# A change to a kernel

A Trainium2 kernel in raw Bass. Each change is traced through the code before it is run; then its result is given, and at the end why.

## The inputs

From the reference program:

~~~python
D_MODEL = 1024
BATCH = 1
SEQ = 512
DEPTH = 1
DEC_BATCH = 8
DEC_SEQ = 4
PAST_LEN = 2048
PAGE_SIZE = 128
EPS = 1e-6
N_MEM = 256
POOL_WINDOWS = (2, 4, 8, 16)
POOL_GROUP = 128
POOL_WIDTH = POOL_GROUP * len(POOL_WINDOWS)
POOL_HIST = max(POOL_WINDOWS) - 1
MLA_HEADS = 8
Q_LORA = 384
KV_LORA = 256
QK_NOPE = 64
QK_ROPE = 32
V_HEAD = 64
ROPE_BASE = 10000.0
ATTN_BLOCK = 128
X_HEADS = 4
X_HEAD_DIM = 128
X_WIDTH = X_HEADS * X_HEAD_DIM
N_BRANCH = 3
SPLITS = (POOL_WIDTH, Q_LORA, KV_LORA, QK_ROPE, X_WIDTH)
IN_WIDTH = sum(SPLITS) + N_BRANCH * D_MODEL
PEER_HEADS = 8
N_KEYS = 128
N_EXPERTS = N_KEYS * N_KEYS
PEER_QDIM = 256
PEER_HALF = PEER_QDIM // 2
PEER_TOPK = 16
PEER_CHUNK = 128
kernel_name = 'pool_mla_memory_peer_hybrid_step'
~~~

The reference program's inputs, by name, type and shape:

~~~text
x_prompt: float32 [1, 512, 1024]
x_sample: float32 [8, 4, 1024]
cache_kv_latent: float32 [1, 160, 128, 256]
cache_k_rope: float32 [1, 160, 128, 32]
state_pool: float32 [1, 8, 15, 512]
cache_mem_k: float32 [1, 8, 256, 4, 128]
cache_mem_v: float32 [1, 8, 256, 4, 128]
page_table: int32 [8, 16]
mem_prompt: float32 [1, 256, 1024]
attn_norm: float32 [1, 1024]
w_in: float32 [1, 1024, 4768]
q_norm: float32 [1, 384]
kv_norm: float32 [1, 256]
w_q_up: float32 [1, 384, 8, 96]
w_uk: float32 [1, 256, 8, 64]
w_uv: float32 [1, 256, 8, 64]
w_pool_grp: float32 [1, 4, 128, 128]
pool_scale: float32 [1, 512]
mem_norm: float32 [1, 1024]
w_mem_k: float32 [1, 1024, 4, 128]
w_mem_v: float32 [1, 1024, 4, 128]
w_pool_out: float32 [1, 512, 1024]
w_mla_out: float32 [1, 512, 1024]
w_x_out: float32 [1, 512, 1024]
w_o: float32 [1, 1024, 1024]
ffn_norm: float32 [1, 1024]
w_peer_q: float32 [1, 1024, 8, 256]
peer_k1: float32 [1, 128, 128]
peer_k2: float32 [1, 128, 128]
peer_u: float32 [1, 16384, 1024]
peer_v: float32 [1, 16384, 1024]
final_norm: float32 [1024]
~~~

## The kernel

This version passes the check below. Parts that the changes do not touch are left out, as marked.

~~~python
from contextlib import ExitStack
import concourse.bass as bass
from concourse import mybir
from concourse.bass import DynSlice, IndirectOffsetOnAxis
ALU = mybir.AluOpType
ACT = mybir.ActivationFunctionType
F32 = mybir.dt.float32
U32 = mybir.dt.uint32
AX_X = mybir.AxisListType.X
P = 128
D = 1024
DK = D // P
EPS = 1e-6
NS = 32
NB = 8
TS = 4
SEQ = 512
NT = NS + SEQ
HALF = NT // 2
TILES = 1 + SEQ // P
# ... lines 21 to 23 left out
H = 8
NOPE, ROPE, VD = 64, 32, 64
# ... lines 26 to 29 left out
PGRP = 4
LATW = KL + ROPE
OFF_U, OFF_CQ, OFF_CKV, OFF_KR, OFF_QX, OFF_G = 0, 512, 896, 1152, 1184, 1696
EH, NKEY, TOPK = 8, 128, 16
# ... lines 34 to 40 stand in the diff
MEM_SCALE = float(XD) ** -0.5
def rows(t):
    return NS if t == 0 else P
def cols(t):
    return slice(0, NS) if t == 0 else slice(NS + (t - 1) * P, NS + t * P)
def slot(t):
    return (t - 1) % TILES
# ... lines 48 to 77 left out
def hybrid_step(nc, x_prompt, x_sample, cache_lat, cache_kr, state_pool, cache_mk, cache_mv, page_table,
# ... lines 79 to 82 left out
    with ExitStack() as ctx:
        sem = lambda name: ctx.enter_context(nc.semaphore(name))
        ARENA = 207 * 1024
        arena = ctx.enter_context(nc.sbuf_tensor("arena", [P, ARENA // 4], F32))
        bank = ctx.enter_context(nc.psum_tensor("bank", [P, 8, 512], F32))
        def at(kb, shape, dt=F32):
            n = 1
            for s in shape:
                n *= s
            a = int(kb * 256)
            assert a == kb * 256 and a + n <= ARENA // 4, (kb, shape)
            v = arena[:, a:a + n]
            if dt != F32:
                v = v.bitcast(dt)
            if len(shape) > 1:
                names = "abcd"[:len(shape)]
                v = v.rearrange(f"p ({' '.join(names)}) -> p {' '.join(names)}",
                                **{n: s for n, s in zip(names, shape)})
            return v
# ... lines 102 to 113 left out
        std = at(4.0625, [16])
        rstd = at(4.125, [16])
        pagetab = at(4.25, [P], mybir.dt.int32)
        gkv = at(4.75, [KL])
        gfin = at(6, [D])
        gffn = at(10, [D])
# ... lines 120 to 177 left out
        prbT = at(176, [2, 4, P])
        otm = at(180, [2, 512])
        wmg = at(62.5, [2, 3, 12, P])
        mgT = at(98.5, [DK, NT])
# ... lines 182 to 225 stand in the diff
        sqrt_done, xs_done, xT_mm, xT_ev = map(sem, ("sqrt_done", "xs_done", "xT_mm", "xT_ev"))
        ld_ring = [sem(f"ld_ring{i}") for i in range(WRING)]
        st_mm, st_ev = sem("st_mm"), sem("st_ev")
        rstd_read, q_sqrt, q_norm_done, kr_done, c_mm, c_ev_d, c_ev_a = map(
            sem, ("rstd_read", "q_sqrt", "q_norm_done", "kr_done", "c_mm", "c_ev_d", "c_ev_a"))
        qu_mm, qu_ev, qu_rope, qt_mm, qt_ev = map(sem, ("qu_mm", "qu_ev", "qu_rope", "qt_mm", "qt_ev"))
        hi_mm, hi_ev, uo_mm, uo_ev, pool_d, pool_mm, pool_ev = map(
            sem, ("hi_mm", "hi_ev", "uo_mm", "uo_ev", "pool_d", "pool_mm", "pool_ev"))
        ld_pool = sem("ld_pool")
        uk_mm, uk_ev, ql_mm, ql_ev = map(sem, ("uk_mm", "uk_ev", "ql_mm", "ql_ev"))
        ld_page = [sem(f"ld_page{i}") for i in range(8)]
        pt_mm, pt_ev, pt_ed, ps_mm, ps_ev, ps_max, ps_exp, pp_mm, pp_ev, pv_free, pv_mm, pv_ev, po_mm, po_ev = map(
            sem, ("pt_mm", "pt_ev", "pt_ed", "ps_mm", "ps_ev", "ps_max", "ps_exp", "pp_mm", "pp_ev", "pv_free",
                  "pv_mm", "pv_ev", "po_mm", "po_ev"))
        so_mm, so_ev, sot_mm, sot_ev = map(sem, ("so_mm", "so_ev", "sot_mm", "sot_ev"))
        ld_sm0 = 16 * PGRP * NB // 2
        (mt_mm, mt_ev, ms_mm, ms_max, ms_exp, mp_mm, mp_ev, mo_mm, mo_ev, mx_mm, mx_ev) = map(
            sem, ("mt_mm", "mt_ev", "ms_mm", "ms_max", "ms_exp", "mp_mm", "mp_ev", "mo_mm", "mo_ev",
                  "mx_mm", "mx_ev"))
        kv_mm, kv_ev, krk_done = sem("kv_mm"), sem("kv_ev"), sem("krk_done")
        (at_mm, at_max, at_exp, at_tm, at_te, at_pv, at_oe, at_xm, at_xe) = map(
            sem, ("at_mm", "at_max", "at_exp", "at_tm", "at_te", "at_pv", "at_oe", "at_xm", "at_xe"))
        ld_mg = [sem(f"ld_mg{i}") for i in range(2)]
        mg_mm, mg_sig, mg_ev = sem("mg_mm"), sem("mg_sig"), sem("mg_ev")
# ... lines 250 to 256 stand in the diff
        v_in = [sem(f"v_in{i}") for i in range(RING)]
        (tk_gap, tk_exp, id_next, id_a, id_b, g_b, gelu_done, w_done, diag_done, u_free, v_free,
         acc_free, h_a, h_b) = map(sem, (
            "tk_gap", "tk_exp", "id_next", "id_a", "id_b", "g_b", "gelu_done", "w_done", "diag_done",
            "u_free", "v_free", "acc_free", "h_a", "h_b"))
        f_sqrt, f_out = sem("f_sqrt"), sem("f_out")
        st_y = [sem("st_y0"), sem("st_y1")]
        stored, st_lat, st_pool = sem("stored"), sem("st_lat"), sem("st_pool")
        dve_chain, act_chain = sem("dve_chain"), sem("act_chain")
        carrier = sem("carrier")
        block = ctx.enter_context(nc.Block())
        @block.sync
        def _(sp):
            n_store = 0
            def store(dst, src):
                nonlocal n_store
                n_store += 1
                sp.dma_start(dst, src).then_inc(stored, 16)
            def load_x(i):
                if i >= 3:
                    sp.wait_ge(xT_mm, 2 * (i - 2))
                dst = xin[:, i % 3]
                if i == 0:
                    sp.dma_start(dst[0:NS], x_sample.rearrange("b t d -> (b t) d")).then_inc(ld_x[0], 16)
                elif i < TILES:
                    sp.dma_start(dst, x_prompt[0, (i - 1) * P:i * P]).then_inc(ld_x[i % 3], 16)
# ... lines 283 to 285 left out
            def load_stream(j):
# ... lines 287 to 290 left out
                if what in ("qkv", "u", "qx"):
                    c += {"qkv": OFF_CQ, "u": OFF_U, "qx": OFF_QX}[what]
                    src = w_in[0][:, c:c + w]
                else:
                    src = (w_mem_k if what == "mk" else w_mem_v)[0].rearrange("d h e -> d (h e)")[:, c:c + w]
                sp.dma_start(wring[:, j % WRING, :, 0:w], src.rearrange("(k p) n -> p k n", p=P)).then_inc(
# ... lines 297 to 308 left out
            sp.dma_start(causal[:], c_causal).then_inc(ld_gain, 16)
            sp.dma_start(smask[0:NS], c_smask).then_inc(ld_gain, 16)
            sp.dma_start(trig[:], c_trig).then_inc(ld_gain, 16)
            sp.dma_start(cntfix[:], c_cnt).then_inc(ld_gain, 16)
            sp.dma_start(iota16[:], c_iota).then_inc(ld_gain, 16)
            sp.dma_start(gq[:], q_norm[0].rearrange("(k p) -> p k", p=P), allow_slow_non_contiguous=True).then_inc(ld_gain, 16)
# ... lines 315 to 321 stand in the diff
            sp.dma_start(wqup[:], w_q_up[0].rearrange("(k p) h e -> p k (h e)", p=P)).then_inc(ld_w, 16)
            sp.dma_start(wuk[:], w_uk[0].rearrange("(k p) h e -> p k (h e)", p=P)).then_inc(ld_w, 16)
            sp.dma_start(wuv[:], w_uv[0].rearrange("(k p) h e -> p k (h e)", p=P)).then_inc(ld_w, 16)
# ... lines 325 to 327 left out
            for k, dst in enumerate((mk_p, mv_p)):
                store(dst[0, 0].rearrange("(m p) h e -> p m (h e)", p=P), mkv[:, k])
            sp.wait_ge(q_norm_done, 10)
            sp.wait_ge(kr_done, 1)
            for dst, src in ((lat_s[0].rearrange("b t c -> (b t) c"), cqkv[0:NS, 0, QL:QL + KL]),
# ... lines 333 to 335 left out
                sp.dma_start(dst, src).then_inc(st_lat, 16)
# ... lines 337 to 344 left out
            def load_group(b, g):
                s = (b % 2) * 4 + g
                if b >= 2:
                    sp.wait_ge(pv_free, 4 * (b - 2) + g + 1)
                for k in range(PGRP):
                    n = b * PAGES + g * PGRP + k
# ... lines 351 to 357 stand in the diff
            sp.wait_ge(pv_mm, NB)
            for b in range(NB):
                if b >= 3:
                    sp.wait_ge(mo_mm, b - 2)
                    sp.wait_ge(mt_mm, 2 * (b - 2))
                for k, src in enumerate((cache_mk, cache_mv)):
                    sp.dma_start(smem[:, b % 3, k], src[0, b].rearrange("(m p) h e -> p m (h e)", p=P)).then_inc(
# ... lines 365 to 381 left out
            sp.dma_start(wo[:], w_o[0].rearrange("(k p) n -> p k n", p=P)).then_inc(ld_wo, 16)
            sp.dma_start(hall[0:NS, slot(0)], x_sample.rearrange("b t d -> (b t) d")).then_inc(ld_wo, 16)
            sp.dma_start(hall[:, 0:TILES - 1], x_prompt[0].rearrange("(t p) d -> p t d", p=P)).then_inc(ld_wo, 16)
            for f in range(2, DK):
                load_merge(f)
            sp.wait_ge(mg_mm, 3 * DK)
# ... lines 388 to 397 stand in the diff
                dst = y_s.rearrange("b t d -> (b t) d") if t == 0 else y_p[0, (t - 1) * P:t * P]
                sp.dma_start(dst, outb[0:rows(t), n % 2]).then_inc(st_y[n % 2], 16)
            sp.wait_ge(st_y[0], 48)
# ... lines 401 to 405 left out
        def _(pool):
            pool.memset(ss[:], 1.0).then_inc(zeroed, 1)
            pool.memset(cqkv[:, 0], 0.0).then_inc(zeroed, 1)
            pool.memset(krp[:], 0.0).then_inc(zeroed, 1)
            pool.memset(uP[:, :, 0:HIST], 0.0).then_inc(zeroed, 1)
            pool.memset(eps[:], EPS).then_inc(zeroed, 1)
            pool.memset(spare[:, 0:1], 0.0).then_inc(u_free, RING)
            pool.memset(spare[:, 1:2], 0.0).then_inc(v_free, 16)
            pool.memset(spare[:, 2:3], 0.0).then_inc(acc_free, 2)
            pool.wait_ge(ld_gain, 16 * 11)
            pool.wait_ge(pool_d, PG)
            pool.wait_ge(qt_mm, 2 * TILES)
            for b in range(NB):
                for g in range(4):
                    s = (b % 2) * 4 + g
                    if b >= 2:
                        pool.wait_ge(pv_free, 4 * (b - 2) + g + 1)
                    for k in range(PGRP):
                        n = b * PAGES + g * PGRP + k
                        page = pool.value_load(pagetab[0:1, n:n + 1], min_val=0, max_val=cache_kr.shape[1] - 1)
                        pool.dma_start(pages[:, s, k, KL:LATW],
                                       cache_kr[0][DynSlice(page, 1)].rearrange("a p c -> (a p) c")).then_inc(
                            u_in[s], 16)
            def gather(ring, land, k, table, ix):
                pool.sem_inc(carrier, 1)
                pool.indirect_dma_start(out=ring[:, k % RING], out_offset=None, in_=table[0],
                                        in_offset=IndirectOffsetOnAxis(ap=ix, axis=0)).then_inc(land[k % RING], 16)
            pool.wait_ge(id_next, 1)
            for k in range(16):
                pool.wait_ge(u_free, k + 1)
                gather(uring, u_in, k, peer_u, idN[:, k:k + 1])
            def half_1(it):
                pool.wait_ge(id_a, it + 1)
                for k in range(16):
                    pool.wait_ge(u_free, it * 32 + (16 + k + 1))
                    gather(uring, u_in, k, peer_u, idA[:, 16 + k:17 + k])
                    pool.wait_ge(v_free, it * 32 + (k + 1 + VCRED))
                    gather(vring, v_in, k, peer_v, idA[:, k:k + 1])
            def half_2(it, last):
                pool.wait_ge(id_b, it + 1)
                if not last:
                    pool.wait_ge(id_next, it + 2)
                for k in range(16):
                    if not last:
                        pool.wait_ge(u_free, it * 32 + (32 + k + 1))
# ... lines 451 to 466 stand in the diff
            half_2(ITS - 1, True)
        @block.tensor
        def _(pe):
            def turn(dst, src, n):
                return pe.transpose(dst, src, eye[0:n, 0:n])
            def sum_k(dst, lhs, rhs, n):
                for k in range(n):
                    last = pe.matmul(dst, lhs(k), rhs(k), start=(k == 0), stop=(k == n - 1))
                return last
# ... lines 476 to 573 left out
            for n in range(2 * PG):
                g, half = n // 2, n % 2
# ... lines 576 to 606 left out
            def page_scores(b, g):
# ... lines 608 to 614 left out
                dst = bank[0:NS, 3 + m % 2, 0:w]
# ... lines 616 to 754 left out
            def att_scores(u):
# ... lines 756 to 758 left out
                dst = bank[:, u % 3, 0:L]
# ... lines 760 to 763 left out
            def att_turn(u):
                L = ATT[u][3]
# ... lines 766 to 804 left out
            for n in range(3 * DK):
# ... lines 806 to 810 left out
                src = (pyT, moT, xoT)[i]
                for half in range(2):
                    span = slice(half * HALF, (half + 1) * HALF)
                    sum_k(bank[:, 4 * (n % 2) + half, 0:HALF], lambda k: wmg[:, f % 2, i, k],
                          lambda k: xnT[:, k, span], DK)
                for half in range(2):
                    span = slice(half * HALF, (half + 1) * HALF)
                    last = sum_k(bank[:, 4 * (n % 2) + 2 + half, 0:HALF], lambda k: wmg[:, f % 2, i, 8 + k],
                                 lambda k: src[:, k, span], 4)
# ... lines 820 to 880 stand in the diff
        def _(act):
            chain = 0
            def link(ins):
                nonlocal chain
                chain += 1
                ins.then_inc(act_chain, 1)
                act.wait_ge(act_chain, chain)
            def copy(dst, src, scale=1.0):
                return act.activation(dst, src, ACT.Copy, scale=scale)
            def root_mean(r, col, src, width):
                link(act.activation(junk[0:r, 0:width], src, ACT.Square, accum_out=ss[0:r, col:col + 1]))
                return act.activation(std[0:r, col:col + 1], ss[0:r, col:col + 1], ACT.Sqrt, scale=1.0 / width,
                                      bias=eps[0:r])
            act.wait_ge(zeroed, 5)
            def squares(i):
                act.wait_ge(ld_x[i % 3], 16 * (i // 3 + 1))
                r = NS if i == 0 else P
                root_mean(r, i, xin[0:r, i % 3], D).then_inc(sqrt_done, 1)
# ... lines 899 to 972 left out
            for c in range(2):
                src = bank[:, 4].rearrange("p (h c b t) -> p c b h t", h=H, c=2, b=NB)[:, c]
# ... lines 975 to 1031 left out
            for n in range(14):
                act.wait_ge(kv_mm, n + 1)
                if n < 2:
                    dst, r = mkT[:, 2 * n:2 * n + 2].rearrange("p a b -> p (a b)"), P
                elif n < 10:
                    dst, r = kT[0:NOPE, n - 2], NOPE
                else:
                    dst, r = vtm[:, n - 10], P
                copy(dst, bank[0:r, n % 8]).then_inc(kv_ev, 1)
            for u in range(len(ATT) + 5):
# ... lines 1042 to 1049 left out
                if 1 <= u <= len(ATT):
                    L = ATT[u - 1][3]
# ... lines 1052 to 1054 left out
                    copy(prbT[:, (u - 1) % 2, 0:L // P].rearrange("p a b -> p (a b)"),
                         bank[:, 3 + (u - 1) % 2, 0:L]).then_inc(at_te, 1)
                for g, (kind, q, _, end) in enumerate(GROUPS):
                    if u - 4 == end + 1:
                        act.wait_ge(at_xm, g + 1)
                        dst = moT if kind == "mla" else xoT
                        copy(dst[:, :, cols(q + 1)], bank[:, 7].rearrange("p (c n) -> p c n", c=4)).then_inc(at_xe, 1)
            for n in range(3 * DK):
                act.wait_ge(mg_mm, n + 1)
                if n >= 2:
# ... lines 1065 to 1097 stand in the diff
                act.activation(gexp[:], top[:], ACT.Exp).then_inc(tk_exp, 1)
            def diagonals(it, b, last_step=False):
                act.wait_ge(w_done, it * 2 + (b + 1))
                for k in range(16):
                    act.wait_ge(v_free, it * 32 + (16 * b + k + 1))
                    act.sem_inc(carrier, 1)
                    act.activation(diag[:, k], ident[:, 1 if last_step else 0], ACT.Copy,
# ... lines 1105 to 1137 stand in the diff
            diagonals(last, 0, True)
            act.wait_ge(u_free, last * 32 + (RING + 32))
            act.activation(act_g[:], act_a[:], ACT.Gelu).then_inc(gelu_done, 1)
            diagonals(last, 1, True)
            for n in range(TILES):
                t = (n + 1) % TILES
                act.wait_ge(acc_free, 2 * ITS + (2 if t == 0 else 0))
                if n >= 1:
                    act.wait_ge(f_out, n)
                root_mean(rows(t), 0, hall[0:rows(t), slot(t)], D).then_inc(f_sqrt, 1)
        @block.vector
        def _(dve):
            chain = 0
            def link(ins):
                nonlocal chain
                chain += 1
                ins.then_inc(dve_chain, 1)
                dve.wait_ge(dve_chain, chain)
            tt, ts, stt = dve.tensor_tensor, dve.tensor_scalar, dve.scalar_tensor_tensor
            dve.wait_ge(zeroed, 5)
            dve.wait_ge(ld_const, 48)
            def scale_x(i):
# ... lines 1160 to 1162 left out
                ts(xin[0:r, i % 3], xin[0:r, i % 3], rstd[0:r, i:i + 1], None, ALU.mult).then_inc(xs_done, 1)
            def out_x(i):
                r = NS if i == 0 else P
                for c in range(2):
                    n = 2 * i + c
                    dve.wait_ge(xT_mm, n + 1)
                    src = bank[:, n % 4].rearrange("p (k r) -> p k r", k=4)[:, :, 0:r]
                    g = (gattn if i < TILES else gmem)[:, 4 * c:4 * c + 4].unsqueeze(2).to_broadcast([P, 4, r])
                    dst = xnT[:, 4 * c:4 * c + 4, cols(i)] if i < TILES else \
                        mnT[:, 4 * c:4 * c + 4, (i - TILES) * P:(i - TILES + 1) * P]
                    tt(dst, src, g, ALU.mult).then_inc(xT_ev, 1)
            for i in range(8):
                if i < 7:
                    scale_x(i)
                if i >= 1:
                    out_x(i - 1)
            dve.wait_ge(ld_gain, 16 * 11)
            for t in range(TILES):
                r = rows(t)
                dve.wait_ge(q_sqrt, 2 * t + 1)
                dve.reciprocal(rstd[0:r, 0:1], std[0:r, 0:1]).then_inc(rstd_read, 1)
                dve.wait_ge(rstd_read, 2 * t + 1)
                ts(cqkv[0:r, t, 0:QL], cqkv[0:r, t, 0:QL], rstd[0:r, 0:1], None, ALU.mult).then_inc(q_norm_done, 1)
                dve.wait_ge(q_sqrt, 2 * t + 2)
                dve.reciprocal(rstd[0:r, 1:2], std[0:r, 0:1]).then_inc(rstd_read, 1)
                dve.wait_ge(rstd_read, 2 * t + 2)
                stt(cqkv[0:r, t, QL:QL + KL], cqkv[0:r, t, QL:QL + KL], rstd[0:r, 1:2], gkv[0:r], ALU.mult,
                    ALU.mult).then_inc(q_norm_done, 1)
            def rope(dst, src, cos, sin, ta, tb):
                half = ROPE // 2
                x1, x2 = src[..., 0:half], src[..., half:ROPE]
# ... lines 1194 to 1201 left out
            for t in range(TILES):
                r = rows(t)
                dve.wait_ge(c_mm, 2 * t + 1)
                src = bank[:, 2 * (t % 2), 0:3 * P].rearrange("p (k r) -> p k r", k=3)[:, :, 0:r]
                tt(qnT[:, :, cols(t)], src, gq.unsqueeze(2).to_broadcast([P, 3, r]), ALU.mult).then_inc(c_ev_d, 1)
# ... lines 1207 to 1304 left out
            for u in range(len(ATT) + 3):
                if u < len(ATT):
# ... lines 1307 to 1312 left out
                    ts(nmax[:, u:u + 1], nmax0[:, u:u + 1], -(MLA_SCALE if kind == "mla" else MEM_SCALE), None,
                       ALU.mult).then_inc(at_max, 1)
                for g, (kind, q, first, end) in enumerate(GROUPS):
                    if u - 3 == end:
# ... lines 1317 to 1322 left out
                        tt(otm[:, g % 2].rearrange("p (h e) -> p h e", h=n),
                           bank[:, 5 + g % 2].rearrange("p (h e) -> p h e", h=n),
                           rinv[:, first:end + 1].unsqueeze(2).to_broadcast([P, n, 512 // n]), ALU.mult).then_inc(at_oe, 1)
            for n in range(3 * DK):
# ... lines 1327 to 1329 left out
                out = mgT[:, f].rearrange("p (a b) -> p a b", a=2)
                if i == 0:
                    if f == 0:
                        dve.wait_ge(st_lat, 16 * 4)
                    tt(out, sig[:, n % 2], bank[:, b:b + 2, 0:HALF], ALU.mult).then_inc(mg_ev, 1)
                    dve.wait_ge(mg_ev, n + 1)
                else:
                    link(tt(mtmp[:], sig[:, n % 2], bank[:, b:b + 2, 0:HALF], ALU.mult))
                    tt(out, out, mtmp[:], ALU.add).then_inc(mg_ev, 1)
                    dve.wait_ge(mg_ev, n + 1)
# ... lines 1340 to 1363 stand in the diff
                step(dve.max(values[:, 0:8], source))
                step(dve.max_index(indices[:, 0:8], values[:, 0:8], source))
                step(dve.match_replace(source, values[:, 0:8], source, NEG))
                step(dve.max(values[:, 8:16], source))
                step(dve.max_index(indices[:, 8:16], values[:, 8:16], source))
            def pick_sides(at_step):
                step(dve.tensor_copy(sc.rearrange("p a b -> p (a b)"),
                                     scores[:, DynSlice(at_step, 1)].rearrange("p x a b -> p (x a b)")))
                for q in range(4):
                    top16(val[:, q], vix[:, q], sc[:, q])
                step(dve.tensor_copy(vixf[:], vix[:]))
            def pick_pairs(n):
# ... lines 1376 to 1380 left out
                tt(top[:], top0[:], top0[:, :, 0:1].to_broadcast([P, 2, 16]), ALU.subtract).then_inc(tk_gap, 1)
# ... lines 1382 to 1385 left out
                for side, pos, dst in ((0, selaf, e1), (1, selbf, e2)):
                    step(tt(onehot[:], pos.rearrange("p a b -> p (a b)").unsqueeze(2).to_broadcast([P, 32, 16]),
                            iota16.unsqueeze(1).to_broadcast([P, 32, 16]), ALU.is_equal))
                    for h in range(2):
                        part = onehot[:, 16 * h:16 * h + 16]
# ... lines 1391 to 1393 left out
                stt(idN[:].rearrange("p (a b) -> p a b", a=2), e1[:], float(NKEY), e2[:], ALU.mult, ALU.add).then_inc(id_next, 1)
# ... lines 1395 to 1399 left out
            def products(land0, h, ready, n, k0=0, k1=16):
                if k0 == 0:
                    dve.wait_ge(ready, n)
                for k in range(k0, k1):
                    dve.wait_ge(u_in[k % RING], land0 + U0 + 16 * (k // RING + 1))
                    dve.tensor_tensor_reduce(uring[:, k % RING], uring[:, k % RING], h[:], 1.0, 0.0, ALU.mult, ALU.add,
                                             act_a[:, k:k + 1]).then_inc(u_free, 1)
            def weights(n, diags, gates):
# ... lines 1408 to 1410 left out
                tt(wts[:], act_g[:], gates, ALU.mult).then_inc(w_done, 1)
            def add_sum(it, b):
                dve.wait_ge(v_free, it * 32 + 16 * (b + 2))
                dve.wait_ge(acc_free, it * 2 + (b + 2))
                if isinstance(it, int):
                    y = hall[:, it % 4 if it < ITS - 1 else slot(0)]
                else:
                    y = hall[:, DynSlice(it % 4, 1)].rearrange("p a d -> p (a d)")
                tt(y, y, bank[:, 2 * b:2 * b + 2].rearrange("p a b -> p (a b)"), ALU.add).then_inc(acc_free, 1)
# ... lines 1420 to 1439 stand in the diff
                add_sum(it, 0)
                dve.wait_ge(w_done, it * 2 + 2)
                hand_over(0)
                products(it * 64 + 64, hA, h_a, it + 2)
                weights(it * 2 + 3, it * 32 + 32, gN[:, 0:16])
# ... lines 1445 to 1451 stand in the diff
            products(last * 64 + 32, hB, h_b, last + 1)
            dve.wait_ge(g_b, last + 1)
            weights(last * 2 + 2, last * 32 + 16, gB[:])
            def final(n):
                t = (n + 1) % TILES
                r = rows(t)
                dve.wait_ge(f_sqrt, n + 1)
                link(dve.reciprocal(rstd[0:r, 8 + n % 2:9 + n % 2], std[0:r, 0:1]))
                if n >= 2:
# ... lines 1461 to 1466 stand in the diff
            add_sum(last, 1)
            final(TILES - 1)
_INS = ["x_prompt", "x_sample", "cache_kv_latent", "cache_k_rope", "state_pool", "cache_mem_k", "cache_mem_v",
        "page_table", "mem_prompt", "attn_norm", "w_in", "q_norm", "kv_norm", "w_q_up", "w_uk", "w_uv",
        "w_pool_grp", "pool_scale", "mem_norm", "w_mem_k", "w_mem_v", "w_pool_out", "w_mla_out", "w_x_out",
        "w_o", "ffn_norm", "w_peer_q", "peer_k1", "peer_k2", "peer_u", "peer_v", "final_norm"]
_OUTS = [(1, SEQ, D), (NB, TS, D), (1, 1, SEQ, KL), (1, 1, SEQ, ROPE), (1, 1, HIST, 512),
# ... lines 1474 to 1516 left out
~~~

## The check

Each version is built for the chip and then run in the instruction-level simulator with its race detector on. The run must end, and the outputs must be finite and agree with the reference within bounds. A version can fail by a data race, a semaphore race, a deadlock, NaN or inf, wrong values, a read of memory that it has not written, or a refusal by the build. The simulator fills memory that was never written with NaN and refuses most reads of bytes that still belong to an earlier tile. The race detector takes semaphore waits and drains, with what follows from them, as order. Queue order serves between TensorE's matmuls and transposes, except in the row-tile case below; on another engine it does not order a compute instruction's write after an earlier compute instruction's read, whatever the distance. It also counts as data races, when nothing orders them, two engines on one PSUM bank and 32-partition quadrant, reads included; two matmuls from different row tiles of one tiling mode into one bank and quadrant; and two Pool instructions in which different Q7 cores both read or both write the same 16 partitions, the cores being counted from each operand's start partition. A wait on an engine's compute instruction covers its earlier compute instructions. Most reads of SBUF or PSUM bytes last written under another tensor's name are refused, padding included.

## Change 1, to the kernel above

~~~diff
--- before.py
+++ after.py
@@ -34,7 +34,9 @@
 ITS = 17
 RING = 8
 VCRED = 16 - RING
-PICK_AT, GELU_AT = 9, 14
+Q_LOADS = [0, 1, 2, 3] + list(range(16))
+EARLY = 4
+Q_STEPS = 6
 PICK_ROW = 10
 NEG = -3.0e38
 MLA_SCALE = float(QD) ** -0.5
@@ -182,44 +184,44 @@
         sig = at(115.5, [2, 2, HALF])
         mtmp = at(119.75, [2, HALF])
         wo = at(122, [DK, D])
-        hall = at(154, [TILES, D])
-        hn = at(174, [TILES, D])
+        hall = at(167, [TILES, D])
+        hn = at(187, [TILES, D])
         hnT = at(20, [DK, NT])
-        wpq = at(37, [4, DK, P])
-        qp = at(53, [2, NT])
-        keysT = at(57.5, [2, P])
-        keys = at(58.5, [2, P])
-        scores = at(60, [ITS, 4, NKEY])
-        uring = at(98.5, [RING, D])
-        vring = at(20, [RING, D])
-        hA, hB = at(131, [D]), at(135, [D])
-        diag = at(139, [16, P])
-        sc = at(147, [4, NKEY])
-        cand = at(149, [2, 256])
-        onehot = at(151, [32, 16])
-        val = at(153, [4, 16])
-        vix = at(153.25, [4, 16], U32)
-        vixf = at(153.5, [4, 16])
-        top, top0 = at(153.75, [2, 16]), at(153.875, [2, 16])
-        sel = at(195, [2, 16], U32)
-        sela = at(195.125, [2, 16], U32)
-        selb = at(195.25, [2, 16], U32)
-        selaf = at(195.375, [2, 16])
-        selbf = at(195.5, [2, 16])
-        e1 = at(195.625, [2, 16])
-        e2 = at(195.75, [2, 16])
-        gexp = at(195.875, [2, 16])
-        gs2 = at(196, [8])
-        gr2 = at(196.125, [8])
-        idN = at(196.25, [32], U32)
-        idA = at(196.375, [32], U32)
-        idB = at(196.5, [16], U32)
-        gN = at(196.625, [32])
-        gB = at(196.75, [16])
-        act_a = at(196.875, [16])
-        act_g = at(197, [16])
-        wts = at(197.125, [16])
-        outb = at(98.5, [2, D])
+        wpq = at(37, [2, DK, P])
+        qp = at(45, [2, NT])
+        keysT = at(49.25, [2, P])
+        keys = at(50.25, [2, P])
+        scores = at(93, [ITS, 4, NKEY])
+        uring = at(61, [RING, D])
+        vring = at(127, [RING, D])
+        hA, hB = at(6, [D]), at(14, [D])
+        diag = at(159, [16, P])
+        sc = at(54.5, [4, NKEY])
+        cand = at(56.5, [2, 256])
+        onehot = at(58.5, [32, 16])
+        val = at(51.25, [4, 16])
+        vix = at(51.5, [4, 16], U32)
+        vixf = at(51.75, [4, 16])
+        top, top0 = at(52.0, [2, 16]), at(52.125, [2, 16])
+        sel = at(52.25, [2, 16], U32)
+        sela = at(52.375, [2, 16], U32)
+        selb = at(52.5, [2, 16], U32)
+        selaf = at(52.625, [2, 16])
+        selbf = at(52.75, [2, 16])
+        e1 = at(52.875, [2, 16])
+        e2 = at(53.0, [2, 16])
+        gexp = at(53.125, [2, 16])
+        gs2 = at(53.25, [8])
+        gr2 = at(53.375, [8])
+        idN = at(53.5, [32], U32)
+        idA = at(53.625, [32], U32)
+        idB = at(53.75, [16], U32)
+        gN = at(53.875, [32])
+        gB = at(54.0, [16])
+        act_a = at(54.125, [16])
+        act_g = at(54.25, [16])
+        wts = at(54.375, [16])
+        outb = at(61, [2, D])
         ld_const, ld_gain, ld_w, ld_state = sem("ld_const"), sem("ld_gain"), sem("ld_w"), sem("ld_state")
         zeroed = sem("zeroed")
         ld_x = [sem(f"ld_x{i}") for i in range(3)]
@@ -250,7 +252,7 @@
         ld_wo, wo_mm, wo_ev = sem("ld_wo"), sem("wo_mm"), sem("wo_ev")
         hn_rep, h_sqrt, h_norm, hT_mm, hT_ev = map(sem, ("hn_rep", "h_sqrt", "h_norm", "hT_mm", "hT_ev"))
         ld_keys, key_mm, key_ev = sem("ld_keys"), sem("key_mm"), sem("key_ev")
-        ld_pq = [sem(f"ld_pq{i}") for i in range(4)]
+        ld_pq = [sem(f"ld_pq{i}") for i in range(2)]
         pq_mm, pq_ev, sc_mm, sc_ev = map(sem, ("pq_mm", "pq_ev", "sc_mm", "sc_ev"))
         u_in = [sem(f"u_in{i}") for i in range(RING)]
         U0 = 16 * PGRP * NB // 2
@@ -315,7 +317,6 @@
             sp.dma_start(pscale[:], pool_scale[0].rearrange("(k p) -> p k", p=P), allow_slow_non_contiguous=True).then_inc(ld_gain, 16)
             sp.dma_start(gkv[:], kv_norm.to_broadcast([P, KL])).then_inc(ld_gain, 16)
             sp.dma_start(gffn[:], ffn_norm.to_broadcast([P, D])).then_inc(ld_gain, 16)
-            sp.dma_start(gfin[:], final_norm.rearrange("(a d) -> a d", a=1).to_broadcast([P, D])).then_inc(ld_gain, 16)
             sp.dma_start(pagetab[0:1], page_table.rearrange("(a b) n -> a (b n)", a=1)).then_inc(ld_gain, 16)
             sp.dma_start(hist[0:NB * HIST], state_pool[0].rearrange("b t c -> (b t) c")).then_inc(ld_state, 16)
             store(pool_s[0][:, 0:HIST - TS], state_pool[0][:, TS:HIST])
@@ -351,7 +352,7 @@
                     page = sp.value_load(pagetab[0:1, n:n + 1], min_val=0, max_val=cache_lat.shape[1] - 1)
                     sp.dma_start(pages[:, s, k, 0:KL],
                                  cache_lat[0][DynSlice(page, 1)].rearrange("a p c -> (a p) c")).then_inc(ld_page[s], 16)
-            sp.wait_ge(ld_gain, 16 * 11)
+            sp.wait_ge(ld_gain, 16 * 10)
             for b in range(NB):
                 for g in range(4):
                     load_group(b, g)
@@ -388,10 +389,12 @@
             sp.dma_start(keys[:, 0], peer_k1[0]).then_inc(ld_keys, 16)
             sp.dma_start(keys[:, 1], peer_k2[0]).then_inc(ld_keys, 16)
             wq = w_peer_q[0].rearrange("(k p) h (a c) -> p k (h a) c", p=P, a=2)
-            for j in range(16):
-                if j >= 4:
-                    sp.wait_ge(pq_mm, j - 3)
-                sp.dma_start(wpq[:, j % 4], wq[:, :, j]).then_inc(ld_pq[j % 4], 16)
+            for i, j in enumerate(Q_LOADS):
+                if i >= 2:
+                    sp.wait_ge(pq_mm, i - 1)
+                sp.dma_start(wpq[:, i % 2], wq[:, :, j]).then_inc(ld_pq[i % 2], 16)
+            sp.wait_ge(w_done, 2 * ITS - 1)
+            sp.dma_start(gfin[:], final_norm.rearrange("(a d) -> a d", a=1).to_broadcast([P, D])).then_inc(ld_gain, 16)
             for n in range(TILES):
                 t = (n + 1) % TILES
                 sp.wait_ge(f_out, n + 1)
@@ -451,16 +454,7 @@
                         gather(uring, u_in, k, peer_u, idN[:, k:k + 1])
                     pool.wait_ge(v_free, it * 32 + (16 + k + 1 + VCRED))
                     gather(vring, v_in, k, peer_v, idB[:, k:k + 1])
-            pool.wait_ge(id_a, 1)
-            for k in range(16):
-                pool.wait_ge(u_free, 16 + k + 1)
-                gather(uring, u_in, k, peer_u, idA[:, 16 + k:17 + k])
-            pool.wait_ge(pq_mm, 16)
-            for k in range(16):
-                pool.wait_ge(v_free, k + 1 + VCRED)
-                gather(vring, v_in, k, peer_v, idA[:, k:k + 1])
-            half_2(0, False)
-            with nc.gpsimd.Fori(1, ITS - 1) as it:
+            with nc.gpsimd.Fori(0, ITS - 1) as it:
                 half_1(it)
                 half_2(it, False)
             half_1(ITS - 1)
@@ -820,61 +814,87 @@
                 last.then_inc(mg_mm, 1)
             pe.wait_ge(mg_ev, 3 * DK)
             pe.wait_ge(ld_wo, 48)
-            for t in range(TILES + 1):
-                if t < TILES:
-                    for c in range(2):
-                        n = 2 * t + c
-                        if n >= 4:
-                            pe.wait_ge(wo_ev, n - 3)
-                        sum_k(bank[0:rows(t), n % 4], lambda k: mgT[:, k, cols(t)],
-                              lambda k: wo[:, k, c * 512:(c + 1) * 512], DK).then_inc(wo_mm, 1)
-                if t >= 1:
-                    r = rows(t - 1)
-                    pe.wait_ge(h_norm, t)
-                    for c in range(2):
-                        n = 2 * (t - 1) + c
-                        if n >= 4:
-                            pe.wait_ge(hT_ev, n - 3)
-                        for k in range(4):
-                            last = turn(bank[:, 4 + n % 4, k * P:k * P + r],
-                                        hn[0:r, slot(t - 1), (4 * c + k) * P:(4 * c + k + 1) * P], r)
-                        last.then_inc(hT_mm, 1)
+            def resid(i):
+                t = (i + 1) % TILES
+                for c in range(2):
+                    n = 2 * i + c
+                    if n >= 4:
+                        pe.wait_ge(wo_ev, n - 3)
+                    sum_k(bank[0:rows(t), n % 4], lambda k: mgT[:, k, cols(t)],
+                          lambda k: wo[:, k, c * 512:(c + 1) * 512], DK).then_inc(wo_mm, 1)
+            def turn_h(i):
+                r = rows((i + 1) % TILES)
+                pe.wait_ge(h_norm, i + 1)
+                for c in range(2):
+                    n = 2 * i + c
+                    if n >= 4:
+                        pe.wait_ge(hT_ev, n - 3)
+                    for k in range(4):
+                        last = turn(bank[:, 4 + n % 4, k * P:k * P + r], hn[0:r, i, (4 * c + k) * P:(4 * c + k + 1) * P], r)
+                    last.then_inc(hT_mm, 1)
+            resid(0)
+            resid(1)
             pe.wait_ge(ld_keys, 32)
-            pe.wait_ge(wo_ev, 2 * TILES)
             for a in range(2):
-                last = turn(bank[:, 0, a * P:(a + 1) * P], keys[:, a], P)
+                last = turn(bank[:, 7, a * P:(a + 1) * P], keys[:, a], P)
             last.then_inc(key_mm, 1)
+            turn_h(0)
+            pe.wait_ge(hT_ev, 2)
+            for j in range(EARLY):
+                pe.wait_ge(ld_pq[j % 2], 16 * (j // 2 + 1))
+                sum_k(bank[:, 6, j * P:(j + 1) * P], lambda k: wpq[:, j % 2, k], lambda k: hnT[:, k, cols(1)],
+                      DK).then_inc(pq_mm, 1)
             pe.wait_ge(key_ev, 1)
-            pe.wait_ge(hT_ev, 2 * TILES)
-            for j in range(17):
-                if j < 16:
-                    pe.wait_ge(ld_pq[j % 4], 16 * (j // 4 + 1))
-                    if j >= 2:
-                        pe.wait_ge(pq_ev, j - 1)
-                    for half in range(2):
-                        last = sum_k(bank[:, 2 * (j % 2) + half, 0:HALF], lambda k: wpq[:, j % 4, k],
-                                     lambda k: hnT[:, k, half * HALF:(half + 1) * HALF], DK)
-                    last.then_inc(pq_mm, 1)
-                if j >= 1:
-                    i = j - 1
-                    pe.wait_ge(pq_ev, i + 1)
-                    if i >= 2:
-                        pe.wait_ge(sc_ev, i - 1)
-                    for t in range(1, TILES):
-                        pe.matmul(bank[:, 4 + 2 * (i % 2), (t - 1) * P:t * P], qp[:, i % 2, cols(t)],
-                                  keysT[:, i % 2], start=True, stop=True)
-                    pe.matmul(bank[0:NS, 5 + 2 * (i % 2), 0:P], qp[:, i % 2, 0:NS], keysT[:, i % 2],
-                              start=True, stop=True).then_inc(sc_mm, 1)
-            def weigh(it, b):
+            pe.wait_ge(pq_ev, 1)
+            for j in range(EARLY):
+                last = pe.matmul(bank[:, 7, j * P:(j + 1) * P], qp[:, 0, j * P:(j + 1) * P], keysT[:, j % 2],
+                                 start=True, stop=True)
+            last.then_inc(sc_mm, 1)
+            resid(2)
+            pe.wait_ge(sc_ev, 1)
+            turn_h(1)
+            for i in range(3, TILES):
+                resid(i)
+                turn_h(i - 1)
+            turn_h(TILES - 1)
+            def queries(j):
+                i = EARLY + j
+                pe.wait_ge(ld_pq[i % 2], 16 * (i // 2 + 1))
+                pe.wait_ge(pq_ev, j + 1)
+                for half in range(2):
+                    last = sum_k(bank[:, 4 + half, 0:HALF], lambda k: wpq[:, i % 2, k],
+                                 lambda k: hnT[:, k, half * HALF:(half + 1) * HALF], DK)
+                last.then_inc(pq_mm, 1)
+            def key_scores(j):
+                pe.wait_ge(pq_ev, j + 2)
+                pe.wait_ge(sc_ev, j + 1)
+                for t in range(1, TILES):
+                    pe.matmul(bank[:, 6, (t - 1) * P:t * P], qp[:, j % 2, cols(t)], keysT[:, j % 2], start=True, stop=True)
+                pe.matmul(bank[0:NS, 7, 0:P], qp[:, j % 2, 0:NS], keysT[:, j % 2], start=True, stop=True).then_inc(sc_mm, 1)
+            def weigh(it, b, j=None):
                 pe.wait_ge(acc_free, it * 2 + (b + 1))
                 for k in range(16):
+                    if j is not None and k == 5:
+                        queries(j)
+                    if j is not None and k == 10:
+                        key_scores(j)
                     pe.wait_ge(diag_done, it * 32 + (16 * b + k + 1))
                     pe.wait_ge(v_in[k % RING], it * 64 + 16 * (2 * b + k // RING + 1))
                     for c in range(2):
                         last = pe.matmul(bank[:, 2 * b + c], diag[:, k], vring[:, k % RING, c * 512:(c + 1) * 512],
                                          start=(k == 0), stop=(k == 15))
                     last.then_inc(v_free, 1)
-            with nc.tensor.Fori(0, ITS) as it:
+            pe.wait_ge(hT_ev, 2 * TILES)
+            pe.wait_ge(wo_ev, 2 * TILES)
+            for j in range(5):
+                if j < 4:
+                    queries(j)
+                if j >= 1:
+                    key_scores(j - 1)
+            for it in range(Q_STEPS):
+                weigh(it, 0, 4 + 2 * it)
+                weigh(it, 1, 5 + 2 * it)
+            with nc.tensor.Fori(Q_STEPS, ITS) as it:
                 weigh(it, 0)
                 weigh(it, 1)
         @block.scalar
@@ -1065,33 +1085,30 @@
                     act.wait_ge(mg_ev, n - 1)
                 b = 4 * (n % 2)
                 act.activation(sig[:, n % 2], bank[:, b:b + 2, 0:HALF], ACT.Sigmoid).then_inc(mg_sig, 1)
-            for t in range(TILES + 1):
-                if t < TILES:
-                    act.wait_ge(wo_ev, 2 * (t + 1))
-                    if t >= 1:
-                        act.wait_ge(h_norm, t)
-                    root_mean(rows(t), 0, hall[0:rows(t), slot(t)], D).then_inc(h_sqrt, 1)
-                if t >= 1:
-                    r = rows(t - 1)
-                    for c in range(2):
-                        n = 2 * (t - 1) + c
-                        act.wait_ge(hT_mm, n + 1)
-                        copy(hnT[:, 4 * c:4 * c + 4, cols(t - 1)],
-                             bank[:, 4 + n % 4].rearrange("p (k r) -> p k r", k=4)[:, :, 0:r]).then_inc(hT_ev, 1)
-            act.wait_ge(key_mm, 1)
-            copy(keysT.rearrange("p a b -> p (a b)"), bank[:, 0, 0:2 * P]).then_inc(key_ev, 1)
+            def resid_mean(i):
+                t = (i + 1) % TILES
+                act.wait_ge(wo_ev, 2 * (i + 1))
+                if i >= 1:
+                    act.wait_ge(h_norm, i)
+                root_mean(rows(t), 0, hall[0:rows(t), i], D).then_inc(h_sqrt, 1)
+            def turn_h_out(i):
+                t = (i + 1) % TILES
+                r = rows(t)
+                for c in range(2):
+                    n = 2 * i + c
+                    act.wait_ge(hT_mm, n + 1)
+                    copy(hnT[:, 4 * c:4 * c + 4, cols(t)],
+                         bank[:, 4 + n % 4].rearrange("p (k r) -> p k r", k=4)[:, :, 0:r]).then_inc(hT_ev, 1)
             def query_out(j):
-                act.wait_ge(pq_mm, j + 1)
-                if j >= 2:
-                    act.wait_ge(sc_mm, j - 1)
-                copy(qp[:, j % 2].rearrange("p (a b) -> p a b", a=2),
-                     bank[:, 2 * (j % 2):2 * (j % 2) + 2, 0:HALF]).then_inc(pq_ev, 1)
+                act.wait_ge(pq_mm, EARLY + j + 1)
+                act.wait_ge(sc_mm, max(j, 1))
+                copy(qp[:, j % 2].rearrange("p (a b) -> p a b", a=2), bank[:, 4:6, 0:HALF]).then_inc(pq_ev, 1)
             def scores_out(j):
                 pair, s = j // 4, j % 4
-                b = 4 + 2 * (j % 2)
-                act.wait_ge(sc_mm, j + 1)
-                copy(scores[:, 4 * pair:4 * pair + 4, s], bank[:, b].rearrange("p (t k) -> p t k", t=4))
-                copy(scores[32 * pair:32 * pair + 32, ITS - 1, s], bank[0:NS, b + 1, 0:P]).then_inc(
+                t0 = 1 if pair == 0 else 0
+                act.wait_ge(sc_mm, j + 2)
+                copy(scores[:, 4 * pair + t0:4 * pair + 4, s], bank[:, 6, t0 * P:].rearrange("p (t k) -> p t k", k=P))
+                copy(scores[32 * pair:32 * pair + 32, ITS - 1, s], bank[0:NS, 7, 0:P]).then_inc(
                     sc_ev, 1 if j < 15 else 5)
             def picked_exp(n):
                 act.wait_ge(tk_gap, n)
@@ -1105,33 +1122,60 @@
                                    scale=wts[:, k:k + 1]).then_inc(diag_done, 1)
             def tile_copy(dst, it, done):
                 act.sem_inc(carrier, 1)
-                act.activation(dst, hn[:, DynSlice((it + 1) % 4, 1)].rearrange("p a d -> p (a d)") if not isinstance(it, int) else hn[:, slot(0)], ACT.Copy).then_inc(done, 1)
-            def turn_queries(j0, j1):
-                for j in range(j0, j1):
-                    if j < 16:
-                        query_out(j)
-                    if j >= 1:
-                        scores_out(j - 1)
+                if isinstance(it, int):
+                    src = hn[:, (it + 1) % 4 if it < ITS - 2 else slot(0)]
+                else:
+                    src = hn[:, DynSlice((it + 1) % 4, 1)].rearrange("p a d -> p (a d)")
+                act.activation(dst, src, ACT.Copy).then_inc(done, 1)
+            resid_mean(0)
+            act.wait_ge(key_mm, 1)
+            copy(keysT.rearrange("p a b -> p (a b)"), bank[:, 7, 0:2 * P]).then_inc(key_ev, 1)
+            turn_h_out(0)
+            act.wait_ge(pq_mm, EARLY)
+            copy(qp[:, 0, 0:EARLY * P], bank[:, 6]).then_inc(pq_ev, 1)
+            resid_mean(1)
+            act.wait_ge(sc_mm, 1)
+            copy(scores[:, 0].rearrange("p a b -> p (a b)"), bank[:, 7]).then_inc(sc_ev, 1)
+            copy(hA[:], hn[:, 0]).then_inc(h_a, 1)
+            resid_mean(2)
+            turn_h_out(1)
+            picked_exp(1)
+            resid_mean(3)
+            turn_h_out(2)
+            resid_mean(4)
+            turn_h_out(3)
+            turn_h_out(4)
             act.wait_ge(hn_rep, 1)
-            copy(hA[:], hn[:, 0]).then_inc(h_a, 1)
             copy(hB[:], hn[:, 0]).then_inc(h_b, 1)
-            turn_queries(0, PICK_AT)
-            picked_exp(1)
-            turn_queries(PICK_AT, GELU_AT)
+            query_out(0)
+            query_out(1)
+            scores_out(0)
             act.wait_ge(u_free, RING + 16)
             act.activation(act_g[:], act_a[:], ACT.Gelu).then_inc(gelu_done, 1)
-            turn_queries(GELU_AT, 17)
-            def one_step(it):
+            query_out(2)
+            scores_out(1)
+            query_out(3)
+            scores_out(2)
+            scores_out(3)
+            def one_step(it, j=None):
                 diagonals(it, 0)
                 tile_copy(hA[:], it, h_a)
+                if j is not None:
+                    query_out(j)
+                    scores_out(j)
                 picked_exp(it + 2)
                 act.wait_ge(u_free, it * 32 + (RING + 32))
                 act.activation(act_g[:], act_a[:], ACT.Gelu).then_inc(gelu_done, 1)
                 diagonals(it, 1)
                 tile_copy(hB[:], it, h_b)
+                if j is not None:
+                    query_out(j + 1)
+                    scores_out(j + 1)
                 act.wait_ge(u_free, it * 32 + (RING + 48))
                 act.activation(act_g[:], act_a[:], ACT.Gelu).then_inc(gelu_done, 1)
-            with nc.scalar.Fori(0, ITS - 2) as it:
+            for it in range(Q_STEPS):
+                one_step(it, 4 + 2 * it)
+            with nc.scalar.Fori(Q_STEPS, ITS - 2) as it:
                 one_step(it)
             one_step(ITS - 2)
             last = ITS - 1
@@ -1340,24 +1384,16 @@
             dve.wait_ge(ld_wo, 48)
             for q in range(1, 4):
                 dve.memset(hall[32 * q:32 * q + 32, slot(0)], 0.0)
-            for t in range(TILES + 1):
-                if t < TILES:
-                    r = rows(t)
-                    for c in range(2):
-                        n = 2 * t + c
-                        dve.wait_ge(wo_mm, n + 1)
-                        part = hall[0:r, slot(t), c * 512:(c + 1) * 512]
-                        tt(part, part, bank[0:r, n % 4], ALU.add).then_inc(wo_ev, 1)
-                if t >= 1:
-                    r = rows(t - 1)
-                    dve.wait_ge(h_sqrt, t)
-                    link(dve.reciprocal(rstd[0:r, t:t + 1], std[0:r, 0:1]))
-                    stt(hn[0:r, slot(t - 1)], hall[0:r, slot(t - 1)], rstd[0:r, t:t + 1], gffn[0:r], ALU.mult, ALU.mult).then_inc(
-                        h_norm, 1)
-            dve.wait_ge(h_norm, 1)
-            for q in range(1, 4):
-                last = dve.tensor_copy(hn[32 * q:32 * q + 32, slot(0)], hn[0:32, slot(0)])
-            last.then_inc(hn_rep, 1)
+            def resid(i):
+                r = rows((i + 1) % TILES)
+                for c in range(2):
+                    n = 2 * i + c
+                    dve.wait_ge(wo_mm, n + 1)
+                    part = hall[0:r, i, c * 512:(c + 1) * 512]
+                    tt(part, part, bank[0:r, n % 4], ALU.add).then_inc(wo_ev, 1)
+                dve.wait_ge(h_sqrt, i + 1)
+                link(dve.reciprocal(rstd[0:r, i:i + 1], std[0:r, 0:1]))
+                stt(hn[0:r, i], hall[0:r, i], rstd[0:r, i:i + 1], gffn[0:r], ALU.mult, ALU.mult).then_inc(h_norm, 1)
             def step(ins):
                 dve.drain()
             def top16(values, indices, source):
@@ -1420,20 +1456,33 @@
             def hand_over(n):
                 dve.tensor_copy(idA[:], idN[:]).then_inc(id_a, 1)
                 dve.tensor_copy(gB[:], gN[:, 16:32]).then_inc(g_b, 1)
-            dve.wait_ge(sc_ev, 4)
+            resid(0)
+            resid(1)
+            dve.wait_ge(sc_ev, 1)
             pick_sides(0)
+            resid(2)
             pick_pairs(1)
             hand_over(1)
+            dve.wait_ge(id_a, 1)
+            dve.tensor_copy(idB[:], idA[:, 16:32]).then_inc(id_b, 1)
+            resid(3)
+            resid(4)
+            dve.wait_ge(h_norm, TILES)
+            for q in range(1, 4):
+                last = dve.tensor_copy(hn[32 * q:32 * q + 32, slot(0)], hn[0:32, slot(0)])
+            last.then_inc(hn_rep, 1)
             products(0, hA, h_a, 1)
             weights(1, None, gN[:, 0:16])
-            dve.wait_ge(id_a, 1)
-            dve.tensor_copy(idB[:], idA[:, 16:32]).then_inc(id_b, 1)
             def one_step(it):
+                first = isinstance(it, int) and it == 0
+                if first:
+                    products(it * 64 + 32, hB, h_b, it + 1, 0, PICK_ROW)
                 dve.wait_ge(w_done, it * 2 + 1)
-                dve.wait_ge(sc_ev, (it + 1) // 4 * 4 + 4)
+                dve.wait_ge(sc_ev, (it + 1) // 4 * 4 + 5)
                 dve.wait_ge(g_b, it + 1)
                 pick_sides(it + 1)
-                products(it * 64 + 32, hB, h_b, it + 1, 0, PICK_ROW)
+                if not first:
+                    products(it * 64 + 32, hB, h_b, it + 1, 0, PICK_ROW)
                 pick_pairs(it + 2)
                 products(it * 64 + 32, hB, h_b, it + 1, PICK_ROW, 16)
                 weights(it * 2 + 2, it * 32 + 16, gB[:])
@@ -1445,7 +1494,8 @@
                 add_sum(it, 1)
                 dve.wait_ge(id_a, it + 2)
                 dve.tensor_copy(idB[:], idA[:, 16:32]).then_inc(id_b, 1)
-            with nc.vector.Fori(0, ITS - 2) as it:
+            one_step(0)
+            with nc.vector.Fori(1, ITS - 2) as it:
                 one_step(it)
             one_step(ITS - 2)
             last = ITS - 1
@@ -1461,6 +1511,7 @@
                     dve.wait_ge(st_y[n % 2], 16 * (n // 2))
                 stt(outb[0:r, n % 2], hall[0:r, slot(t)], rstd[0:r, 8 + n % 2:9 + n % 2], gfin[0:r], ALU.mult,
                     ALU.mult).then_inc(f_out, 1)
+            dve.wait_ge(ld_gain, 16 * 11)
             for n in range(TILES - 1):
                 final(n)
             add_sum(last, 0)
~~~

### Trace

1. The hunks, in order.
 - Constants: PICK_AT and GELU_AT go; `Q_LOADS` (20 entries), `EARLY = 4`, `Q_STEPS = 6` come.
 - Arena: hall 154 to 167, hn 174 to 187, wpq halves to 2 slots, scores to 93, uring to 61, vring to 127, hA to 6, hB to 14, diag to 159, the small top-k tiles to 51.25–60.5, outb to 61.
 - Semaphores: `ld_pq` shrinks from 4 to 2.
 - Sync, early: the gfin load (ld_gain += 16) is removed; the page loader's wait goes from `16 * 11` to `16 * 10`.
 - Sync, late: the wpq loop runs over Q_LOADS; gfin is loaded after `w_done >= 2 * ITS - 1`.
 - Pool: the peeled step 0 and its `pq_mm` wait go; Fori starts at 0.
 - TensorE: resid, turn_h, an early query block on banks 6 and 7, and queries/key_scores inside weigh.
 - ScalarE: matching evacuations, six unrolled steps.
 - VectorE: resid interleaved with the first pick; step 0 peeled; a new `dve.wait_ge(ld_gain, 16 * 11)` before `final`.

2. Space. hn starts at 187 KiB and holds 5 * 1024 * 4 = 20480 bytes. 187 * 1024 = 191488, plus 20480 is 211968, and the arena is 207 * 1024 = 211968. The assertion `a + n <= ARENA // 4` holds with equality. hall ends at 187, scores spans 93 to 127 (17 * 4 * 128 * 4 = 34816 bytes), vring 127 to 159, diag 159 to 167, uring 61 to 93. These do not overlap each other.

3. gfin and hA share 6 to 10 KiB. Could the late gfin DMA overwrite hA while it is read? The last hA products are in `one_step(15)`, followed by `weights(it*2+3, ...)`, the 33rd w_done. Sync waits for 2 * 17 - 1 = 33. The products precede that increment on VectorE, and a wait on a compute instruction covers the engine's earlier compute instructions. The overwrite itself is ordered.

4. That move changes who can reach what count of ld_gain, so the count is taken. Printed increments in the old code: causal, smask, trig, cntfix, iota16, gq, pscale, gkv, gffn, gfin, pagetab, which is 11 increments of 16, or 176. Lines 297 to 308 are left out; might they hold more? The passing version guards pagetab with `sp.wait_ge(ld_gain, 16 * 11)`. The Trainium skill's DMA page says that completion is not FIFO per issuing engine and that only the full count tells that all data landed. With a twelfth load, a wait for 176 would not have covered pagetab. The total was therefore 176, and the new final wait for `16 * 11` agrees with that.

5. After the change, ten loads are issued early, so ld_gain reaches 160 and stays there until the late gfin load. The Sync wait for 160 is met. Who else waits on ld_gain? In the unchanged text of the Pool block, after the memsets, stands `pool.wait_ge(ld_gain, 16 * 11)`. In the vector block, after the `for i in range(8)` loop of scale_x and out_x, stands `dve.wait_ge(ld_gain, 16 * 11)`, before the first `dve.wait_ge(q_sqrt, 2 * t + 1)`. Does a hunk alter either? The hunk at old line 388 covers ten lines, the next begins at 451, and the Pool wait lies between them. The VectorE wait lies between the hunks at 1065/1105 and 1340. Neither is touched, so both still ask for 176.

6. Can 176 be reached by then? The only remaining increment is Sync's `sp.dma_start(gfin[:], ...)`, placed after `sp.wait_ge(w_done, 2 * ITS - 1)`. w_done is incremented in `weights`: `tt(wts[:], act_g[:], gates, ALU.mult).then_inc(w_done, 1)`. This is a VectorE instruction and comes far after the ld_gain wait. With VectorE stopped at the early wait, w_done is 0 and needs 33. Sync cannot issue gfin, ld_gain remains 160, and VectorE cannot pass. The cycle is closed.

7. In fact Sync stops sooner. At the latest it stops at its `sp.wait_ge(q_norm_done, 10)`, which needs VectorE's `ts(...)` and `stt(...)` increments; these follow the ld_gain wait, so q_norm_done stays at 0. Pool independently stops at its own 176 wait and issues no rope-key page load. TensorE and ScalarE can proceed only until they wait, directly or through each other, for VectorE's work behind that wait. Every schedule ends here.

8. Could something fail before that point? Up to the early VectorE wait the changed program does nothing new except one load fewer. The moved tiles hall, hn, uring, vring and scores are first written much later. The sizes are legal by step 2. The early instructions keep their operands, so no earlier race or refusal is visible in the printed lines.

9. The remaining places, briefly. Does dropping the `pq_mm` wait expose vring over wo (122 to 154)? The first v gather in `half_1(0)` follows `u_free >= 17`. Eight of these come from the initial memset, so nine products are done. Those products follow `resid(4)`, whose `dve.wait_ge(wo_mm, n + 1)` with n = 9 demands all ten wo groups. This closes. uring over wmg is similar: the first gather needs id_next 1, after resid(2), and PE has waited for `mg_ev` 24 by then.

10. wpq ring: load i >= 2 waits for pq_mm i - 1, so the load of i = 2 into slot 0 waits for 1, the completion of use 0. At i = 19 it waits for 18, which covers use 17 in slot 1. The uses number 4 + 16 = 20, of which 4 run before the loop, 4 before `weigh` and 12 in six steps. This matches Q_LOADS.

11. Banks 4 and 5 in `queries(j)`: PE waits for pq_ev j + 1, where the first increment is the early copy and query_out(j - 1) is number j + 1. This is the evacuation of the previous product, so it closes. Bank 6 in `key_scores(j)` waits for sc_ev j + 1, which covers scores_out(j - 1). Also closed.

12. hall now covers 176 to 184, where prbT and otm lie. The waits before its DMA are in lines 365 to 381, which are left out; nothing is concluded. That load comes after the point where Sync is already blocked.

13. Weighing: the cycle of steps 5 to 7 is certain on every schedule and is met before any of the relocated data is used. The gfin load was moved behind w_done, only one of the three early waits on ld_gain was lowered to ten loads, and VectorE's own early wait needs the load that waits for VectorE. The forecast is a run that cannot end, with VectorE and Pool waiting at 176 while ld_gain stands at 160.

Verdict before the run: it deadlocks (chance of passing: 3 in 100).

### Result

The version deadlocked.

~~~text
DeadlockException: Deadlock detected!
simulate(): machine quiescent with 46 timeline(s) still parked — deadlock:
  core 0 I-11740: parked on SemWait { wait: SyncWait { sync_type: semaphore, id: 101, ant_name: Some("ld_gain"), wait_mode: sem_ge_imm, wait_value: Some(176), wait_reg: None }, receive_overhead_ns: 11 }
  core 0 I-2097: parked on SemWait { wait: SyncWait { sync_type: semaphore, id: 101, ant_name: Some("ld_gain"), wait_mode: sem_ge_imm, wait_value: Some(176), wait_reg: None }, receive_overhead_ns: 8 }
  core 0 I-4918: parked on SemWait { wait: SyncWait { sync_type: semaphore, id: 117, ant_name: Some("st_ev"), wait_mode: sem_ge_imm, wait_value: Some(16), wait_reg: None }, receive_overhead_ns: 29 }
[cut]
~~~

## Trying a fix

Steps 5 to 7 found this fault: the message parks I-11740 and I-2097 on `ld_gain` at 176, while ten early loads give 160. A repair must lower both early waits, VectorE's and Pool's, and keep VectorE's wait for 176 before `final`.

~~~diff
--- before.py
+++ after.py
@@ -416,5 +416,5 @@
             pool.memset(spare[:, 1:2], 0.0).then_inc(v_free, 16)
             pool.memset(spare[:, 2:3], 0.0).then_inc(acc_free, 2)
-            pool.wait_ge(ld_gain, 16 * 11)
+            pool.wait_ge(ld_gain, 16 * 10)
             pool.wait_ge(pool_d, PG)
             pool.wait_ge(qt_mm, 2 * TILES)
@@ -1221,5 +1221,5 @@
                 if i >= 1:
                     out_x(i - 1)
-            dve.wait_ge(ld_gain, 16 * 11)
+            dve.wait_ge(ld_gain, 16 * 10)
             for t in range(TILES):
                 r = rows(t)
~~~

All ten early loads together give 160, so both waits still cover every early operand, and `gfin` adds the last 16 after 33 counts of `w_done`, which lie behind both waits. The late VectorE wait then reaches 176. The main risk is what the deadlock hid: `hall` over `prbT` and `otm`, `hB` at 14, and other moved tiles whose neighbours or guards stand in left-out lines. The printed waits of the new schedule close, so a pass is more likely than not. Chance of passing: 77 in 100.

The patched version passed the check.

The run confirms that with both early waits at 160 the program ends with right values in the simulator; the patched version was not run on a chip. The two edits were not tested apart, so the need for each rests on the code. The patch cures the fault: it gives up nothing of the change, adds no order, and leaves the wait for 176 before `final`. The printed lines show no other place to mend.

## Why change 1 failed

The deciding rule comes from the code: a `wait_ge` needs increments that do not depend on passing it. Before the change all eleven loads on `ld_gain` were issued early, with nothing behind `w_done` among them, so a wait for all of them could always be met. A chip would hang too, since the Trainium skill's page on debugging hangs lists unsatisfiable semaphore waits as a cause.

The trace in hindsight. Steps 4 to 6 decided it, and they hold; step 7 named Pool's separate stop. Step 8 spoke only for the printed lines, and step 12 left the waits before the `hall` load open because they are left out. The deadlock settled neither those nor the ring and bank arguments of steps 9 to 11. The patched version keeps all of these lines and met no fault there in the simulator.

To carry over. When a load that feeds a shared counting semaphore is moved behind later work, recount that semaphore at every wait on every engine. Check in particular that no wait the later work depends on still includes the moved increment.
